# A change to a kernel

A Trainium2 kernel in Tile for eight cores. Each change is traced through the code before it is run; then its result is given, and at the end why.

## The inputs

From the reference program:

~~~python
D_MODEL = 1024
BATCH = 1
SEQ = 256
DEPTH = 1
MEM_LEN = 256
EPS = 1e-6
NEG_INF = -1e30
BIG = 1e30
GLA_HEADS = 4
GLA_DK = 64
GLA_DV = 128
GLA_RANK = 16
GLA_TAU = 16.0
GLA_CHUNK = 64
NSA_HEADS = 8
NSA_KV_GROUPS = 2
NSA_HPG = NSA_HEADS // NSA_KV_GROUPS
NSA_DH = 64
CMP_BLOCK = 32
CMP_STRIDE = 16
CMP_HIDDEN = 128
SLC_BLOCK = 64
SLC_TOPK = 16
WINDOW = 512
Q_BLOCK = 128
REL_BUCKETS = 32
REL_MAX_DIST = 2048
XA_HEADS = 4
XA_DH = D_MODEL // XA_HEADS
PEER_HEADS = 8
PEER_NKEYS = 128
PEER_EXPERTS = PEER_NKEYS * PEER_NKEYS
PEER_TOPK = 16
PEER_DKEY = 128
PEER_TOKEN_CHUNK = 128
IN_SIZES = (GLA_HEADS * GLA_DK, GLA_HEADS * GLA_DK, GLA_HEADS * GLA_DV, GLA_HEADS * GLA_DV, GLA_RANK,
            NSA_HEADS * NSA_DH,
            NSA_KV_GROUPS * NSA_DH, NSA_KV_GROUPS * NSA_DH,
            NSA_KV_GROUPS * NSA_DH, NSA_KV_GROUPS * NSA_DH,
            NSA_KV_GROUPS * NSA_DH, NSA_KV_GROUPS * NSA_DH,
            NSA_HEADS * 3)
IN_COLS = sum(IN_SIZES)
~~~

The reference program's inputs, by name, type and shape, before any split over the cores:

~~~text
x: bfloat16 [1, 256, 1024]
mem: bfloat16 [1, 256, 1024]
rel_bias: bfloat16 [32, 8]
norm_mix: bfloat16 [1, 1024]
w_in: bfloat16 [1, 1024, 2856]
gla_gate_w2: bfloat16 [1, 16, 256]
gla_gate_b: bfloat16 [1, 256]
gla_out_norm: bfloat16 [1, 128]
cmp_pos_k: bfloat16 [1, 32, 64]
cmp_pos_v: bfloat16 [1, 32, 64]
cmp_k_w1: bfloat16 [1, 2048, 128]
cmp_k_w2: bfloat16 [1, 128, 64]
cmp_v_w1: bfloat16 [1, 2048, 128]
cmp_v_w2: bfloat16 [1, 128, 64]
w_out: bfloat16 [1, 1024, 1024]
norm_xattn: bfloat16 [1, 1024]
norm_mem: bfloat16 [1, 1024]
xa_wq: bfloat16 [1, 1024, 1024]
xa_wk: bfloat16 [1, 1024, 1024]
xa_wv: bfloat16 [1, 1024, 1024]
xa_wo: bfloat16 [1, 1024, 1024]
norm_ffn: bfloat16 [1, 1024]
peer_wq: bfloat16 [1, 1024, 1024]
peer_subkeys: bfloat16 [1, 8, 2, 128, 64]
peer_down: bfloat16 [1, 16384, 1024]
peer_up: bfloat16 [1, 16384, 1024]
norm_final: bfloat16 [1024]
~~~

## The kernel

This version passes the check below. Parts that the changes do not touch are left out, as marked.

~~~python
import math
import numpy as np
import concourse.bass as bass
from concourse import mybir
F32 = mybir.dt.float32
F16 = mybir.dt.float16
BF16 = mybir.dt.bfloat16
U8 = mybir.dt.uint8
U32 = mybir.dt.uint32
ALU = mybir.AluOpType
ACT = mybir.ActivationFunctionType
AX = mybir.AxisListType
# ... lines 13 to 57 left out
def kernel(tc, ins, outs, debug=None):
# ... lines 59 to 67 left out
    dma = nc.sync.dma_start
# ... lines 69 to 78 left out
    ):
        def ps(dt=F32):
            n = 512 if dt == F32 else 1024
            return psp.tile([128, n], dt, name="bank", tag="bank")
# ... lines 83 to 87 left out
        def evac(out_ap, in_ap):
            _flip[0] ^= 1
            if _flip[0]:
                nc.vector.tensor_copy(out=out_ap, in_=in_ap)
            else:
                nc.scalar.copy(out=out_ap, in_=in_ap)
        def after(inst, prior):
            tc.add_manual_dep(inst.ins, prior.ins.name,
                              mybir.DependencyInfo(mybir.DependencyClass.Sync, mybir.DependencyReason.DATA), reason="load order")
        def follow(inst, prior):
            tc.add_manual_dep(inst.ins, prior.ins.name,
                              mybir.DependencyInfo(mybir.DependencyClass.NoSync, mybir.DependencyReason.DATA), reason="engine order")
# ... lines 100 to 108 left out
        dma(out=x_sb[:, 0, :], in_=xr[:, 0, :])
# ... lines 110 to 121 left out
        id16 = ka[:, 0:256].bitcast(F16)
        idb = ka[:, 256:512].bitcast(BF16)
# ... lines 124 to 128 left out
        iota = kb[:, 0:256].bitcast(BF16)
        selm = kb[:, 256:384].bitcast(BF16)
        maskt = kb[:, 384:640]
# ... lines 132 to 151 left out
        dma(out=wt[:, :, 320:336], in_=w_in[:, :, 1536:1552])
# ... lines 153 to 162 left out
        gw2 = cst.tile([16, 64], BF16, name="gw2")
        gdma(out=gw2[:], in_=ins["gla_gate_w2"][0][:, bass.ds(ghd64, 64)])
        gb = cst.tile([64, 1], BF16, name="gb")
        gdma(out=gb[:], in_=ins["gla_gate_b"][0][bass.ds(ghd64, 64)].unsqueeze(1))
        prow = cst.tile([16, 256], BF16, name="prow")
        gdma(out=prow[0:8, :], in_=ins["cmp_pos_k"][0].rearrange("(m l) d -> m (l d)", l=4))
        gdma(out=prow[8:16, :], in_=ins["cmp_pos_v"][0].rearrange("(m l) d -> m (l d)", l=4))
        gon = cst.tile([128, 64], BF16, name="gon")
        gdma(out=gon[:], in_=ins["gla_out_norm"][0][bass.ds(gown * 64, 64)].partition_broadcast(128))
        gdma(out=kb[:], in_=t_b[:, :])
        cw2 = cst.tile([128, 2, 64], BF16, name="cw2")
        for n, nm in enumerate(("k", "v")):
            gdma(out=cw2[:, n], in_=ins[f"cmp_{nm}_w2"][0])
        xq = wk.tile([128, 256], BF16, name="xq")
        xown = ins["x"][0].rearrange("(t r p) d -> r t p d", t=2, p=16)
        for j in range(4):
            for t in range(2):
                gdma(out=xq[32 * j + 16 * t:32 * j + 16 * t + 16, :],
                     in_=xown[bass.ds(gpid, 1), t, :, 256 * j:256 * j + 256])
        gf = cst.tile([128, 256], BF16, name="gf")
        for j in range(4):
            gdma(out=gf[32 * j:32 * j + 32, :], in_=ins["norm_final"][256 * j:256 * j + 256].partition_broadcast(32))
        skn = wk.tile([128, 16, 64], BF16, name="skn")
# ... lines 186 to 192 stand in the diff
        xwq = wts.tile([128, 8, 1024], BF16, name="xwq", offset=16384)
        xwqr = ins["xa_wq"][0].rearrange("(k p) c -> p k c", p=128)
        downT = wts.tile([128, 8, 16, 128], BF16, name="downT", offset=32768)
        ups = [wts.tile([128, 8, 1024], BF16, name="up%d" % n, offset=16384 * n) for n in range(2)]
        upr = ins["peer_up"][0].rearrange("(i p) d -> p i d", p=128)
        def load_up(prior):
            for b in range(4):
                d = dma(out=ups[b // 2][:, 4 * (b % 2):4 * (b % 2) + 4], in_=upr[:, 4 * b:4 * b + 4])
                after(d, prior)
        iotax = cst.tile([128, 128, 8], BF16, name="iotax")
        nc.gpsimd.tensor_copy(out=iotax[:], in_=iota.unsqueeze(2).to_broadcast([128, 128, 8]))
        iotak = cst.tile([128, 16, 16], BF16, name="iotak")
        nc.gpsimd.tensor_copy(out=iotak[:], in_=iota16.unsqueeze(2).to_broadcast([128, 16, 16]))
        def rstd_from(ms, out_ap, scale=1.0):
            l = tmp.tile([128, 2], F32, name="lnt")
            n = ms.shape[1]
            nc.scalar.activation(l[:, 0:n], ms, ACT.Ln, bias=eps[:], scale=scale)
            nc.scalar.activation(out_ap, l[:, 0:n], ACT.Exp, scale=-0.5)
        def norm_T(src, gi, dst, interleaved=False, behind=None):
            ss = tmp.tile([128, 2], F32, name="ss2")
            junk = sh.tile([128, 1024], F32, name="junk", offset=49248)
            for t in range(2):
                sq = nc.scalar.activation(junk[:], src[:, t, :], ACT.Square, accum_out=ss[:, t:t + 1])
                if behind is not None:
                    follow(sq, behind)
            rs = tmp.tile([128, 2], F32, name="rs2")
            rstd_from(ss[:], rs[:], 1.0 / 1024)
            hn = sh.tile([128, 2, 1024], F16, name="hn", offset=53344)
            for t in range(2):
                nc.vector.tensor_scalar(out=hn[:, t], in0=src[:, t, :], scalar1=rs[:, t:t + 1], scalar2=None, op0=ALU.mult)
            for kk in range(2):
                p = ps(F16)
                for k in range(4):
                    for t in range(2):
                        c = 4 * kk + k
                        blk = hn[:, t, c:1024:8] if interleaved else hn[:, t, c * 128:c * 128 + 128]
                        nc.tensor.transpose(p[:, k * 256 + t * 128:k * 256 + t * 128 + 128], blk, id16)
                for k in range(4):
                    o = dst[:, 4 * kk + k, :]
                    i = p[:, k * 256:k * 256 + 256]
                    g = gi[:, 4 * kk + k:4 * kk + k + 1]
                    if k % 2:
                        nc.scalar.mul(o, i, g)
                    else:
                        nc.vector.tensor_scalar(out=o, in0=i, scalar1=g, scalar2=None, op0=ALU.mult)
        g0T = cst.tile([128, 8], F32, name="g0T")
        gT = cst.tile([128, 3, 8], F32, name="gT")
        pg = ps(BF16)
        nc.tensor.transpose(pg[:, 0:8], g0row[:], idb[0:8, 0:8])
        nc.vector.tensor_copy(out=g0T[:], in_=pg[:, 0:8])
        hnT = sh.tile([128, 8, 256], F16, name="hnT", offset=35136)
        norm_T(x_sb, g0T, hnT)
        pr = ps()
        nc.tensor.matmul(pr[0:1, :], lhsT=relc[:], rhs=oh[:], start=True, stop=True)
        rrow = cst.tile([1, 512], BF16, name="rrow")
        nc.scalar.copy(out=rrow[:], in_=pr[0:1, :])
        dma(out=rdram[:, :], in_=rrow[:])
        hank = cst.tile([128, 384], BF16, name="hank")
        hsrc = bass.AP(tensor=rdram[:, :].tensor, offset=0, ap=[[1, 128], [1, 384]])
        dma(out=hank[:], in_=hsrc)
        cw1 = sh.tile([128, 2, 8, 2, 128], BF16, name="cw1", offset=14656)
        for n, nm in enumerate(("k", "v")):
            dma(out=cw1[:, n], in_=ins[f"cmp_{nm}_w1"][0].rearrange("(m p t) h -> p m t h", p=128, t=2))
        mem_sb = sh.tile([128, 2, 1024], BF16, name="mem_sb", offset=31040)
        dma(out=mem_sb[:], in_=ins["mem"][0].rearrange("(t p) d -> p t d", p=128))
        wkv = sh.tile([128, 2, 8, 128], BF16, name="wkv", offset=22848)
        dma(out=wkv[:, 0], in_=ins["xa_wk"][0].rearrange("(p k) c -> p k c", k=8))
        dma(out=wkv[:, 1], in_=ins["xa_wv"][0].rearrange("(p k) c -> p k c", k=8))
# ... lines 261 to 267 stand in the diff
            pg = ps(BF16)
            nc.tensor.transpose(pg[:, 0:16], grow[:], idb[0:16, 0:16])
            for two in range(2):
                nc.tensor.transpose(pg[:, 32 + 16 * two:48 + 16 * two], prow[:, two:256:2], idb[0:16, 0:16])
            nc.vector.tensor_copy(out=gT[:, 0:2], in_=pg[:, 0:16].rearrange("p (a b) -> p a b", a=2))
            nc.gpsimd.tensor_copy(out=gT[:, 2], in_=gmem[:])
            posT = cst.tile([128, 2, 2, 8], F16, name="posT")
            nc.vector.tensor_copy(out=posT[:], in_=pg[:, 32:64].rearrange("p (a b c) -> p a b c", a=2, b=2))
            return posT
        def projT(c0, c1):
            p = ps()
# ... lines 279 to 285 left out
        nc.scalar.copy(out=kwT[:], in_=p[0:64, 0:256])
        p = projT(0, 128)
        qk = sh.tile([64, 2, 256], F32, name="qk", offset=47200)
        nc.scalar.mul(qk[:, 0, :], p[0:64, 0:256], 0.125)
        nc.vector.tensor_copy(out=qk[:, 1, :], in_=p[64:128, 0:256])
        p = ps()
        nc.tensor.matmul(p[0:64, 0:256], lhsT=gw2[:], rhs=glrT[:], start=True, stop=True)
        gbf = cst.tile([64, 1], F32, name="gbf")
        nc.vector.tensor_copy(out=gbf[:], in_=gb[:])
        az = tmp.tile([64, 256], F32, name="az", bufs=1)
        nc.scalar.activation(az[:], p[0:64, 0:256], ACT.Abs, bias=gbf[:])
        zz = wk.tile([64, 256], F32, name="zz", tag="zz")
        nc.vector.tensor_scalar(out=zz[:], in0=p[0:64, 0:256], scalar1=gbf[:], scalar2=0.0, op0=ALU.add, op1=ALU.min)
        nc.scalar.activation(az[:], az[:], ACT.Exp, scale=-1.0)
        nc.scalar.activation(az[:], az[:], ACT.Ln, bias=1.0)
        nc.vector.tensor_tensor(out=zz[:], in0=zz[:], in1=az[:], op=ALU.subtract)
        bT = wk.tile([64, 256], F32, name="bT", tag="bT")
        ones = cst.tile([64, 256], F32, name="ones")
# ... lines 304 to 310 left out
        at = wk.tile([128, 3, 128], F16, name="at")
        nc.gpsimd.memset(at[:], 0.0)
        HALF = (128, 64, 32)
        fr = tmp.tile([64, 3, 256], F32, name="fr", bufs=1)
        for n, L in enumerate(HALF):
            hv = lambda a: a.rearrange("p (b h l) -> p b h l", h=2, l=L)
# ... lines 317 to 325 left out
        for n in range(2):
            for two in range(2):
                nc.gpsimd.tensor_copy(out=win[:, n, :, two, 15:16], in_=posT[:, two, n, :].unsqueeze(2))
                for g in range(4):
                    base = p[64 * two + 32 * n:64 * two + 32 * n + 32, g:g + 1]
                    src = bass.AP(tensor=base.tensor, offset=base.offset, ap=[list(base.ap[0]), [4, 8], [16, 15]])
# ... lines 332 to 334 left out
                    else:
                        nc.scalar.copy(out=o, in_=src)
        zn = sh.tile([128, 2, 323], F32, name="zn", offset=43328)
        v16 = sh.tile([128, 2, 320], F16, name="v16", offset=45920)
        for t in range(2):
            p = ps()
            for k in range(8):
                nc.tensor.matmul(p[:, 0:323], lhsT=hnT[:, k, 128 * t:128 * t + 128], rhs=wn[:, k, :], start=(k == 0), stop=(k == 7))
            nc.scalar.copy(out=zn[:, t, :], in_=p[:, 0:323])
            nc.vector.tensor_copy(out=v16[:, t, :], in_=p[:, 0:320])
        gates = wk.tile([128, 2, 3], F32, name="gates")
        nc.scalar.activation(gates[:], zn[:, :, 320:323], ACT.Exp, scale=-1.0)
        nc.vector.tensor_scalar(out=gates[:], in0=gates[:], scalar1=1.0, scalar2=None, op0=ALU.add)
        nc.vector.reciprocal(out=gates[:], in_=gates[:])
        nc.vector.tensor_tensor(out=gates[:, 0, 0:1], in0=gates[:, 0, 0:1], in1=any31, op=ALU.mult)
        o_sb = wk.tile([128, 2, 128], F16, name="o_sb")
        kinds = ((kwT, 256, 2), (ksT, 192, 1))
        lall = wk.tile([128, 2, 3], F32, name="lall")
        pes = []
        for t in range(2):
            nk = 128 * (t + 1)
            qs = nqT[:, 128 * t:128 * t + 128]
            pS = ps()
            for n, (kT, _, _) in enumerate(kinds):
                o = pS[:, 256 * n:256 * n + nk]
                nc.tensor.matmul(o, lhsT=jb, rhs=hank[:, 128 - 128 * t:256], start=(n == 0), stop=False, skip_group_check=True)
                nc.tensor.matmul(o, lhsT=qs, rhs=kT[:, 0:nk], start=False, stop=True, skip_group_check=True)
            nm = tmp.tile([128, 2], F32, name="nm")
            nc.vector.tensor_reduce(out=nm[:], in_=pS[:].rearrange("p (a b) -> p a b", a=2)[:, :, 0:nk], axis=AX.X, op=ALU.max, negate=True)
            pe = tmp.tile([128, 2, 256], F16, name="pe")
# ... lines 365 to 440 stand in the diff
                nc.tensor.matmul(p[:, 16 * n:16 * n + 16], lhsT=cw1[:, n, m // 2, m % 2, :], rhs=win[:, n, m // 2, m % 2, :],
                                 start=(n == 0 and m == 0), stop=(m == 15), skip_group_check=True)
        ca = tmp.tile([128, 2, 16], F32, name="ca")
        nc.vector.tensor_copy(out=ca[:], in_=p[:, 0:32].rearrange("p (a b) -> p a b", a=2))
        xx = tmp.tile([128, 2, 15], F32, name="cxx")
        nc.vector.tensor_tensor(out=xx[:], in0=ca[:, :, 0:15], in1=ca[:, :, 15:16].to_broadcast([128, 2, 15]), op=ALU.add)
        u = tmp.tile([128, 2, 15], F32, name="cu")
        nc.vector.tensor_tensor(out=u[:], in0=xx[:], in1=xx[:], op=ALU.mult)
        nc.vector.tensor_scalar(out=u[:], in0=u[:], scalar1=0.044715, scalar2=1.0, op0=ALU.mult, op1=ALU.add)
        nc.vector.tensor_tensor(out=u[:], in0=u[:], in1=xx[:], op=ALU.mult)
        nc.scalar.activation(u[:], u[:], ACT.Exp, scale=-2.0 * math.sqrt(2.0 / math.pi))
        nc.vector.tensor_scalar(out=u[:], in0=u[:], scalar1=1.0, scalar2=None, op0=ALU.add)
        nc.vector.reciprocal(out=u[:], in_=u[:])
        cg = tmp.tile([128, 2, 15], F16, name="cg")
        nc.vector.tensor_tensor(out=cg[:], in0=u[:], in1=xx[:], op=ALU.mult)
        p = ps()
# ... lines 457 to 459 left out
        p = ps()
        nc.tensor.matmul(p[0:15, 0:64], lhsT=cg[:, 1], rhs=cw2[:, 1, :], start=True, stop=True)
        vcm = wk.tile([15, 64], F16, name="vcm")
        nc.scalar.copy(out=vcm[:], in_=p[0:15, 0:64])
        pC = ps()
        for t in range(2):
            c0 = 31 if t else 159
            o = pC[:, 16 * t:16 * t + 15]
            nc.tensor.matmul(o, lhsT=jb, rhs=hank[:, c0:c0 + 16 * 14 + 1:16], start=(t == 0), stop=False, skip_group_check=True)
            nc.tensor.matmul(o, lhsT=nqT[:, 128 * t:128 * t + 128], rhs=kcT[:], start=False, stop=True, skip_group_check=True)
# ... lines 470 to 472 left out
        for t in range(2):
            nc.scalar.activation(pc[:, t, 0:15], pC[:, 16 * t:16 * t + 15], ACT.Exp, bias=nmc[:, t:t + 1], accum_out=lall[:, t, 0:1])
        gl = wk.tile([128, 2, 3], F32, name="gl")
        nc.vector.reciprocal(out=gl[:], in_=lall[:])
        nc.vector.tensor_tensor(out=gl[:], in0=gl[:], in1=gates[:], op=ALU.mult)
        pT = ps(F16)
        for t in range(2):
# ... lines 480 to 485 stand in the diff
            for n, (_, vo, _) in enumerate(kinds):
                for kt in range(t + 1):
                    nc.tensor.matmul(pO[:, 64 * n:64 * n + 64], lhsT=pts[:, n, kt, :], rhs=v16[:, kt, vo:vo + 64],
                                     start=(n == 0 and kt == 0), stop=(kt == t), skip_group_check=True)
            nc.tensor.matmul(pO[:, 128:192], lhsT=ptc[:, 128 * t:128 * t + 128], rhs=vcm[:], start=False, stop=True, skip_group_check=True)
            acc = tmp.tile([128, 64], F32, name="nacc")
# ... lines 492 to 497 stand in the diff
        oT = wk.tile([128, 256], F16, name="oT")
        nc.vector.tensor_copy(out=oT[:], in_=pT[:, 0:256])
        psend = wts.tile([128, 2, 1024], F16, name="psend", offset=2048)
        for t in range(2):
            for hf in range(2):
                p = ps()
                nc.tensor.matmul(p[:], lhsT=oT[:, 128 * t:128 * t + 128], rhs=wo2[:, 512 * hf:512 * hf + 512], start=True, stop=True)
                o = psend[:, t, 512 * hf:512 * hf + 512]
                if hf:
                    ps_copy = nc.scalar.copy(out=o, in_=p[:])
                else:
                    nc.vector.tensor_copy(out=o, in_=p[:])
        kvall = wk.tile([128, 8, 512], F16, name="kvall")
        def allgather(dst, src, pat, **kw):
            with tc.collective(replica_groups=GROUPS, shared_outs=[dst], sems=1, **kw) as cc:
                inc = cc.remote_dma_broadcast_einops(dst, src, remote_sem=cc.sems[0], repeat=pat)
                cc.wait_inc(cc.sems[0], inc, acquire=[dst])
        def alltoall(dst, src, pat):
# ... lines 516 to 566 stand in the diff
                for j in range(4):
                    nc.tensor.matmul(p[32 * j:32 * j + 32, 0:256], lhsT=lhs_of(k), rhs=w[:, k, 256 * j:256 * j + 256],
                                     start=(k == 0), stop=(k == 7))
            return p
        def local_rstd(h, nm):
            ss = tmp.tile([128, 1], F32, name="lss")
            jk = tmp.tile([128, 256], F32, name="ljk", bufs=1)
            nc.scalar.activation(jk[:], h[:], ACT.Square, accum_out=ss[:])
            p = ps()
            nc.tensor.matmul(p[:, 0:1], lhsT=bm, rhs=ss[:], start=True, stop=True)
            rs = tmp.tile([128, 1], F32, name="lrs")
            nc.vector.tensor_scalar(out=rs[:], in0=p[:, 0:1], scalar1=1e-6, scalar2=None, op0=ALU.add)
            nc.gpsimd.tensor_tensor(out=rs[:], in0=rs[:], in1=pw[:, 0:1], op=ALU.pow)
            return rs
        def transpose_local(src, dst, gi=None):
            p = ps(F16)
            for q in range(2):
                nc.tensor.transpose(p[:, 128 * q:128 * q + 128], src[:, 128 * q:128 * q + 128], id16)
            pv = p[:, 0:256].rearrange("p (q j t) -> p q j t", q=2, j=4)
            if gi is None:
                nc.vector.tensor_copy(out=dst[:], in_=p[:, 0:256].rearrange("p (q c) -> p q c", q=2))
            else:
                for q in range(2):
                    g = gT[:, gi, :].rearrange("p (j q) -> p q j", q=2)[:, q, :].unsqueeze(2).to_broadcast([128, 4, 32])
                    nc.vector.tensor_tensor(out=dst[:, q, :].rearrange("p (j t) -> p j t", j=4), in0=pv[:, q], in1=g, op=ALU.mult)
        def select_sum(parts):
            p = ps()
            for t in range(2):
                for j in range(4):
                    nc.tensor.matmul(p[32 * j:32 * j + 32, 0:256], lhsT=selm[:, 32 * t:32 * t + 32],
                                     rhs=parts[t][:, 256 * j:256 * j + 256], start=(t == 0), stop=(t == 1))
            return p
# ... lines 599 to 604 stand in the diff
        nc.vector.tensor_tensor(out=h1[:], in0=p[:, 0:256], in1=xq[:], op=ALU.add)
        hn2T = wk.tile([128, 2, 128], F16, name="hn2T", tag="kwT")
# ... lines 607 to 612 stand in the diff
        transpose_local(q16, qT)
        pS = ps()
        for q in range(2):
# ... lines 616 to 621 stand in the diff
        l = tmp.tile([128, 1], F32, name="xl")
        nc.scalar.activation(pe[:], pS[:, 0:256], ACT.Exp, bias=nm[:], accum_out=l[:])
        nc.vector.reciprocal(out=l[:], in_=l[:])
        pn = wk.tile([128, 256], F16, name="xpn", tag="xpn")
# ... lines 626 to 631 stand in the diff
            for mc in range(2):
                nc.tensor.matmul(pA[:, 32 * cidx:32 * cidx + 32], lhsT=kvall[:, cidx, 256 + 128 * mc:384 + 128 * mc],
                                 rhs=pnT[:, mc, 32 * h:32 * h + 32], start=(cidx == 0 and mc == 0), stop=(mc == 1), skip_group_check=True)
# ... lines 635 to 649 stand in the diff
            i = h2[32 * j:32 * j + 32, :]
            r = rs[32 * j:32 * j + 32, :]
            if j % 2:
                nc.scalar.mul(o, i, r)
            else:
                nc.vector.tensor_scalar(out=o, in0=i, scalar1=r, scalar2=None, op0=ALU.mult)
        hall = sh.tile([32, 8, 1024], F16, name="hall", offset=0)
        allgather(hall[:], hsend[:], "R p c -> S p R c")
# ... lines 658 to 663 stand in the diff
        scores = []
        for q in range(2):
            p = ps()
            for j in range(4):
                nc.tensor.matmul(p[32 * j:32 * j + 32, 0:256], lhsT=pqT[:, q, 32 * j:32 * j + 32], rhs=bd[:, 2 * j + q, :], start=True, stop=True)
            s = tmp.tile([128, 2, 128], F32, name="sk")
            nc.scalar.copy(out=s[:], in_=p[:, 0:256].rearrange("p (a b) -> p a b", a=2))
            scores.append(s)
        hT = sh.tile([128, 8, 256], F16, name="hT", offset=49152)
        for k in range(8):
            p = ps(F16)
            for r in range(8):
                nc.tensor.transpose(p[:, 32 * r:32 * r + 32], hall[:, r, 128 * k:128 * k + 128], id16[0:32, 0:32])
# ... lines 677 to 688 stand in the diff
                for k in range(8):
                    nc.tensor.matmul(p[:, 256 * ii:256 * ii + 256], lhsT=downT[:, k, i, :], rhs=hT[:, k, :],
                                     start=(ii == 0 and k == 0), stop=(k == 7), skip_group_check=True)
            nc.scalar.activation(gel[:, 2 * ib:2 * ib + 2, :].rearrange("p a b -> p (a b)"), p[:], ACT.Gelu_apprx_tanh)
        ge = tmp.tile([128, 2, 16], F32, name="gex", bufs=1)
        euler = cst.tile([128, 16], F32, name="euler")
        nc.gpsimd.memset(euler[:], math.e)
        tvs = wk.tile([128, 2, 16], F32, name="tvs")
        for q in range(2):
# ... lines 698 to 710 left out
            nc.vector.tensor_tensor(out=cand[:], in0=v[:, 0, :].unsqueeze(2).to_broadcast([128, 16, 16]),
                                    in1=v[:, 1, :].unsqueeze(1).to_broadcast([128, 16, 16]), op=ALU.add)
# ... lines 713 to 715 left out
            c2 = tmp.tile([128, 256], F32, name="cand2", bufs=1)
# ... lines 717 to 721 left out
            nc.vector.tensor_scalar(out=ge[:, q], in0=tv, scalar1=tv[:, 0:1], scalar2=None, op0=ALU.subtract)
# ... lines 723 to 728 left out
            eng = nc.vector if q else nc.gpsimd
            eq = tmp.tile([128, 2, 16, 16], BF16, name="eq")
            nc.vector.tensor_tensor(out=eq[:], in0=iotak[:].unsqueeze(1).to_broadcast([128, 2, 16, 16]),
                                    in1=abf[:].unsqueeze(2).to_broadcast([128, 2, 16, 16]), op=ALU.is_equal)
            eng.tensor_tensor(out=eq[:], in0=eq[:], in1=ixf[:].unsqueeze(3).to_broadcast([128, 2, 16, 16]), op=ALU.mult)
            nc.vector.tensor_reduce(out=ent[:, 0:2, q, :], in_=eq[:].rearrange("p h a k -> p h k a"), axis=AX.X, op=ALU.add)
        gl = tmp.tile([128, 2], F32, name="gsum")
        nc.vector.tensor_reduce(out=gl[:], in_=ge[:], axis=AX.X, op=ALU.add)
        nc.vector.reciprocal(out=gl[:], in_=gl[:])
        nc.vector.tensor_tensor(out=ent[:, 2], in0=ge[:], in1=gl[:].unsqueeze(2).to_broadcast([128, 2, 16]), op=ALU.mult)
        entT = wk.tile([128, 3, 32], F32, name="entT")
        nc.vector.transpose(out=entT[:].rearrange("p a b -> p (a b)"), in_=ent[:].rearrange("p a q k -> p (a q k)"))
        ent16 = wk.tile([128, 3, 32], BF16, name="ent16")
        nc.vector.tensor_copy(out=ent16[:], in_=entT[:])
        grecv = []
        for t in range(2):
            gsend = sh.tile([128, 8, 16, 16], BF16, name="gsend%d" % t, offset=16384 + 4096 * t)
            for half in range(2):
                c = 2 * t + half
                ohs = stg.tile([128, 2, 1024], BF16, name="dst")
# ... lines 749 to 765 stand in the diff
            gr = sh.tile([128, 8, 16, 16], BF16, name="grecv%d" % t, offset=24576 + 4096 * t)
            alltoall(gr[:], gsend[:], "R p S i t -> S p R i t")
            grecv.append(gr)
        act = sh.tile([128, 16, 2, 8, 16], BF16, name="act", offset=40960)
        yrecv = []
        for t in range(2):
            for ib in range(8):
                sl = slice(2 * ib, 2 * ib + 2)
                nc.vector.tensor_tensor(out=act[:, sl, t],
                                        in0=gel[:, sl, :].rearrange("p a (r t c) -> p a r t c", r=8, t=2)[:, :, :, t, :],
                                        in1=grecv[t][:].rearrange("p r i c -> p i r c")[:, sl], op=ALU.mult)
            py = [ps() for _ in range(2)]
# ... lines 778 to 781 left out
            ysend = sh.tile([128, 1024], BF16, name="ysend%d" % t, offset=53248 + 2048 * t)
            nc.vector.tensor_copy(out=ysend[:, 0:512], in_=py[0][:])
            nc.scalar.copy(out=ysend[:, 512:1024], in_=py[1][:])
            yr = sh.tile([128, 1024], BF16, name="yrecv%d" % t, offset=16384 + 2048 * t)
            alltoall(yr[:], ysend[:], "R (S p) c -> S (R p) c")
            yrecv.append(yr)
        p = select_sum([y[:] for y in yrecv])
        h3 = wk.tile([128, 256], F32, name="h3", tag="zz")
        nc.vector.tensor_tensor(out=h3[:], in0=p[:, 0:256], in1=h2[:], op=ALU.add)
        rs = local_rstd(h3, "c")
        h3g = wk.tile([128, 256], F32, name="h3g", tag="bT")
        nc.vector.tensor_tensor(out=h3g[:], in0=h3[:], in1=gf[:], op=ALU.mult)
        osend = wk.tile([32, 1024], BF16, name="osend", tag="hsend")
        for j in range(4):
            sl = slice(32 * j, 32 * j + 32)
            o = osend[:, 256 * j:256 * j + 256]
            if j == 3:
                nc.scalar.mul(o, h3g[sl, :], rs[sl, :])
            else:
                nc.vector.tensor_scalar(out=o, in0=h3g[sl, :], scalar1=rs[sl, :], scalar2=None, op0=ALU.mult)
# ... lines 802 to 806 left out
~~~

## The check

Each version is built for the chip and then run in the instruction-level simulator with its race detector on. The run must end, and the outputs must be finite and agree with the reference within bounds. A version can fail by a data race, a semaphore race, a deadlock, NaN or inf, wrong values, a read of memory that it has not written, or a refusal by the build. The simulator fills memory that was never written with NaN and refuses most reads of bytes that still belong to an earlier tile. Tile gives a tile its slot at its first write; tiles of one tag take their slots in the order in which the code first writes them, while other ready work may be reordered; a deadlock over slots is found when the kernel is built.

## Change 1, to the kernel above

~~~diff
--- before.py
+++ after.py
@@ -186,7 +186,10 @@
         dn = ins["peer_down"][0].rearrange("(i p) d -> p i d", p=128)
         dstage = {}
         def down_load(b):
-            dst = stg.tile([128, 2, 1024], BF16, name="dst")
+            if b in (3, 4, 5, 6):
+                dst = stg.tile([128, 2, 1024], BF16, name="dst")
+            else:
+                dst = sh.tile([128, 2, 1024], BF16, name="dst%d" % b, offset={0: 0, 1: 4096, 2: 8192, 7: 35136}[b])
             dstage[b] = dst
             return dma(out=dst[:], in_=dn[:, 2 * b:2 * b + 2])
         wo2 = wts.tile([128, 1024], BF16, name="wo2", offset=0)
@@ -261,7 +264,7 @@
         dma(out=skn[:], in_=ins["peer_subkeys"][0].rearrange("h f k d -> k (h f) d"))
         for h in range(2):
             dma(out=wo2[64 * h:64 * h + 64, :], in_=ins["w_out"][0][bass.ds(pid * 64 + 512 * h, 64), :])
-        for b in range(2):
+        for b in range(8):
             down_load(b)
         dma(out=xwq[:, 0:4], in_=xwqr[:, 0:4])
         def late_constants():
@@ -365,76 +368,6 @@
             for n, (_, _, gi) in enumerate(kinds):
                 nc.scalar.activation(pe[:, n, 0:nk], pS[:, 256 * n:256 * n + nk], ACT.Exp, bias=nm[:, n:n + 1], accum_out=lall[:, t, gi:gi + 1])
             pes.append(pe)
-        d3 = tmp.tile([64, 3, 256], F32, name="d3", bufs=1)
-        def centred(eng, out, blk, refpos):
-            bv = bT[:].rearrange("p (n b) -> p n b", b=blk)
-            eng.tensor_tensor(out=out.rearrange("p (n b) -> p n b", b=blk), in0=bv,
-                              in1=bv[:, :, refpos:refpos + 1].to_broadcast([64, 256 // blk, blk]), op=ALU.subtract)
-        dd = tmp.tile([64, 256], F32, name="dd", bufs=1)
-        ed = tmp.tile([64, 2, 256], F32, name="ed", bufs=1)
-        centred(nc.gpsimd, dd[:], 32, 16)
-        for n, L in enumerate(HALF):
-            nb = 128 // L
-            hv = lambda a_: a_.rearrange("p (b h l) -> p b h l", h=2, l=L)
-            bv, dv = hv(bT[:]), hv(d3[:, n])
-            ref = bv[:, :, 0, L - 1:L].to_broadcast([64, nb, L])
-            nc.vector.tensor_tensor(out=dv[:, :, 0], in0=ref, in1=bv[:, :, 0], op=ALU.subtract)
-            nc.vector.tensor_tensor(out=dv[:, :, 1], in0=bv[:, :, 1], in1=ref, op=ALU.subtract)
-        nc.scalar.activation(d3[:], d3[:], ACT.Exp, scale=1.0 / 16.0)
-        nc.vector.tensor_scalar(out=ed[:, 0], in0=dd[:], scalar1=1280.0, scalar2=None, op0=ALU.min)
-        nc.vector.tensor_scalar(out=ed[:, 1], in0=dd[:], scalar1=-1.0, scalar2=1280.0, op0=ALU.mult, op1=ALU.min)
-        edx = nc.scalar.activation(ed[:], ed[:], ACT.Exp, scale=1.0 / 16.0)
-        nc.vector.tensor_tensor(out=fr[:], in0=fr[:], in1=d3[:], op=ALU.mult)
-        nc.vector.tensor_tensor(out=ed[:], in0=ed[:], in1=qk[:], op=ALU.mult)
-        p = ps()
-        nc.tensor.matmul(p[:, 0:128], lhsT=fr[:, 0, 0:128], rhs=fr[:, 0, 128:256], start=True, stop=True)
-        nc.scalar.copy(out=at[:, 2, :], in_=p[:, 0:128])
-        p = ps()
-        zrow = cst.tile([1, 256], F16, name="zrow")
-        nc.gpsimd.memset(zrow[:], 0.0)
-        nc.tensor.matmul(p[:, 0:256], lhsT=zrow[:, 0:128], rhs=zrow[:], start=True, stop=False, skip_group_check=True)
-        def block(s0, t0, L, lhs, rhs, tile):
-            o = 128 * tile
-            nc.tensor.matmul(p[s0:s0 + L, o + t0:o + t0 + L], lhsT=lhs[:, o + s0:o + s0 + L], rhs=rhs[:, o + t0:o + t0 + L],
-                             start=False, stop=True, skip_group_check=True)
-        for m in range(4):
-            for t in range(2):
-                block(32 * m, 32 * m, 32, ed[:, 1], ed[:, 0], t)
-        for m in range(2):
-            for t in range(2):
-                block(64 * m, 64 * m + 32, 32, fr[:, 2], fr[:, 2], t)
-        for t in range(2):
-            block(0, 64, 64, fr[:, 1], fr[:, 1], t)
-        nc.vector.copy_predicated(out=at[:, 0:2, :].rearrange("p a b -> p (a b)"), mask=maskt, data=p[:, 0:256])
-        ptss = []
-        for t in range(2):
-            pe = pes[t]
-            pT = ps(F16)
-            for n in range(2):
-                for kt in range(t + 1):
-                    nc.tensor.transpose(pT[:, (2 * n + kt) * 128:(2 * n + kt) * 128 + 128], pe[:, n, 128 * kt:128 * kt + 128], id16)
-            pts = tmp.tile([128, 2, 2, 128], F16, name="pts")
-            nc.vector.tensor_copy(out=pts[:, :, 0:t + 1, :], in_=pT[:, 0:512].rearrange("p (a b c) -> p a b c", a=2, b=2)[:, :, 0:t + 1, :])
-            ptss.append(pts)
-        silu = wk.tile([128, 2, 64], F32, name="silu")
-        grz = zn[:, :, 64:128]
-        nc.scalar.activation(silu[:], grz, ACT.Exp, scale=-1.0)
-        nc.vector.tensor_scalar(out=silu[:], in0=silu[:], scalar1=1.0, scalar2=None, op0=ALU.add)
-        nc.vector.reciprocal(out=silu[:], in_=silu[:])
-        nc.gpsimd.tensor_tensor(out=silu[:], in0=silu[:], in1=grz, op=ALU.mult)
-        for t in range(2):
-            nc.gpsimd.tensor_tensor(out=silu[:, t, :], in0=silu[:, t, :], in1=gon[:], op=ALU.mult)
-        for t in range(2):
-            p = ps()
-            pairs = ((0, 0),) if t == 0 else ((2, 0), (1, 1))
-            for n, (a, tk) in enumerate(pairs):
-                nc.tensor.matmul(p[:, 0:192], lhsT=at[:, a, :], rhs=v16[:, tk, 0:192], start=(n == 0), stop=(n == len(pairs) - 1))
-            ss = tmp.tile([128, 1], F32, name="gss")
-            jk = tmp.tile([128, 128], F32, name="gjk", bufs=1)
-            nc.scalar.activation(jk[:].rearrange("p (a b) -> p a b", a=2), p[:, 0:256].rearrange("p (a b) -> p a b", a=2)[:, :, 0:64], ACT.Square, accum_out=ss[:])
-            rs = tmp.tile([128, 1], F32, name="grs")
-            rstd_from(ss[:], rs[:], 1.0 / 128)
-            nc.vector.scalar_tensor_tensor(out=o_sb[:, t, 0:64], in0=p[:, 0:64], scalar=rs[:], in1=silu[:, t, :], op0=ALU.mult, op1=ALU.mult)
         p = ps()
         for n in range(2):
             for m in range(16):
@@ -480,6 +413,76 @@
             nc.tensor.transpose(pT[0:15, 128 * t:128 * t + 128], pc[:, t, 0:15], id16)
         ptc = tmp.tile([15, 256], F16, name="ptc", bufs=1)
         nc.scalar.copy(out=ptc[:], in_=pT[0:15, 0:256])
+        d3 = tmp.tile([64, 3, 256], F32, name="d3", bufs=1)
+        def centred(eng, out, blk, refpos):
+            bv = bT[:].rearrange("p (n b) -> p n b", b=blk)
+            eng.tensor_tensor(out=out.rearrange("p (n b) -> p n b", b=blk), in0=bv,
+                              in1=bv[:, :, refpos:refpos + 1].to_broadcast([64, 256 // blk, blk]), op=ALU.subtract)
+        dd = tmp.tile([64, 256], F32, name="dd", bufs=1)
+        ed = tmp.tile([64, 2, 256], F32, name="ed", bufs=1)
+        centred(nc.gpsimd, dd[:], 32, 16)
+        for n, L in enumerate(HALF):
+            nb = 128 // L
+            hv = lambda a_: a_.rearrange("p (b h l) -> p b h l", h=2, l=L)
+            bv, dv = hv(bT[:]), hv(d3[:, n])
+            ref = bv[:, :, 0, L - 1:L].to_broadcast([64, nb, L])
+            nc.vector.tensor_tensor(out=dv[:, :, 0], in0=ref, in1=bv[:, :, 0], op=ALU.subtract)
+            nc.vector.tensor_tensor(out=dv[:, :, 1], in0=bv[:, :, 1], in1=ref, op=ALU.subtract)
+        nc.scalar.activation(d3[:], d3[:], ACT.Exp, scale=1.0 / 16.0)
+        nc.vector.tensor_scalar(out=ed[:, 0], in0=dd[:], scalar1=1280.0, scalar2=None, op0=ALU.min)
+        nc.vector.tensor_scalar(out=ed[:, 1], in0=dd[:], scalar1=-1.0, scalar2=1280.0, op0=ALU.mult, op1=ALU.min)
+        nc.scalar.activation(ed[:], ed[:], ACT.Exp, scale=1.0 / 16.0)
+        nc.vector.tensor_tensor(out=fr[:], in0=fr[:], in1=d3[:], op=ALU.mult)
+        ed_op = nc.vector.tensor_tensor(out=ed[:], in0=ed[:], in1=qk[:], op=ALU.mult)
+        p = ps()
+        nc.tensor.matmul(p[:, 0:128], lhsT=fr[:, 0, 0:128], rhs=fr[:, 0, 128:256], start=True, stop=True)
+        nc.scalar.copy(out=at[:, 2, :], in_=p[:, 0:128])
+        p = ps()
+        zrow = cst.tile([1, 256], F16, name="zrow")
+        nc.gpsimd.memset(zrow[:], 0.0)
+        nc.tensor.matmul(p[:, 0:256], lhsT=zrow[:, 0:128], rhs=zrow[:], start=True, stop=False, skip_group_check=True)
+        def block(s0, t0, L, lhs, rhs, tile):
+            o = 128 * tile
+            nc.tensor.matmul(p[s0:s0 + L, o + t0:o + t0 + L], lhsT=lhs[:, o + s0:o + s0 + L], rhs=rhs[:, o + t0:o + t0 + L],
+                             start=False, stop=True, skip_group_check=True)
+        for m in range(4):
+            for t in range(2):
+                block(32 * m, 32 * m, 32, ed[:, 1], ed[:, 0], t)
+        for m in range(2):
+            for t in range(2):
+                block(64 * m, 64 * m + 32, 32, fr[:, 2], fr[:, 2], t)
+        for t in range(2):
+            block(0, 64, 64, fr[:, 1], fr[:, 1], t)
+        nc.vector.copy_predicated(out=at[:, 0:2, :].rearrange("p a b -> p (a b)"), mask=maskt, data=p[:, 0:256])
+        ptss = []
+        for t in range(2):
+            pe = pes[t]
+            pT = ps(F16)
+            for n in range(2):
+                for kt in range(t + 1):
+                    nc.tensor.transpose(pT[:, (2 * n + kt) * 128:(2 * n + kt) * 128 + 128], pe[:, n, 128 * kt:128 * kt + 128], id16)
+            pts = tmp.tile([128, 2, 2, 128], F16, name="pts")
+            nc.vector.tensor_copy(out=pts[:, :, 0:t + 1, :], in_=pT[:, 0:512].rearrange("p (a b c) -> p a b c", a=2, b=2)[:, :, 0:t + 1, :])
+            ptss.append(pts)
+        silu = wk.tile([128, 2, 64], F32, name="silu")
+        grz = zn[:, :, 64:128]
+        nc.scalar.activation(silu[:], grz, ACT.Exp, scale=-1.0)
+        nc.vector.tensor_scalar(out=silu[:], in0=silu[:], scalar1=1.0, scalar2=None, op0=ALU.add)
+        follow(nc.vector.reciprocal(out=silu[:], in_=silu[:]), ed_op)
+        nc.gpsimd.tensor_tensor(out=silu[:], in0=silu[:], in1=grz, op=ALU.mult)
+        for t in range(2):
+            nc.gpsimd.tensor_tensor(out=silu[:, t, :], in0=silu[:, t, :], in1=gon[:], op=ALU.mult)
+        for t in range(2):
+            p = ps()
+            pairs = ((0, 0),) if t == 0 else ((2, 0), (1, 1))
+            for n, (a, tk) in enumerate(pairs):
+                nc.tensor.matmul(p[:, 0:192], lhsT=at[:, a, :], rhs=v16[:, tk, 0:192], start=(n == 0), stop=(n == len(pairs) - 1))
+            ss = tmp.tile([128, 1], F32, name="gss")
+            jk = tmp.tile([128, 128], F32, name="gjk", bufs=1)
+            gsq = nc.scalar.activation(jk[:].rearrange("p (a b) -> p a b", a=2), p[:, 0:256].rearrange("p (a b) -> p a b", a=2)[:, :, 0:64], ACT.Square, accum_out=ss[:])
+            rs = tmp.tile([128, 1], F32, name="grs")
+            rstd_from(ss[:], rs[:], 1.0 / 128)
+            nc.vector.scalar_tensor_tensor(out=o_sb[:, t, 0:64], in0=p[:, 0:64], scalar=rs[:], in1=silu[:, t, :], op0=ALU.mult, op1=ALU.mult)
         for t in range(2):
             pts = ptss[t]
             pO = ps()
@@ -492,6 +495,41 @@
             nc.vector.tensor_scalar(out=acc[:], in0=pO[:, 0:64], scalar1=gl[:, t, 2:3], scalar2=None, op0=ALU.mult)
             nc.vector.scalar_tensor_tensor(out=acc[:], in0=pO[:, 64:128], scalar=gl[:, t, 1:2], in1=acc[:], op0=ALU.mult, op1=ALU.add)
             nc.vector.scalar_tensor_tensor(out=o_sb[:, t, 64:128], in0=pO[:, 128:192], scalar=gl[:, t, 0:1], in1=acc[:], op0=ALU.mult, op1=ALU.add)
+        memT = sh.tile([128, 8, 256], F16, name="memT", offset=39232)
+        norm_T(mem_sb, gT[:, 2, :], memT, interleaved=True, behind=gsq)
+        kvs = wk.tile([128, 512], F16, name="kvs")
+        p = ps()
+        for k in range(8):
+            nc.tensor.matmul(p[:, 0:256], lhsT=wkv[:, 0, k, :], rhs=memT[:, k, :], start=(k == 0), stop=(k == 7))
+        evac(kvs[:, 0:256], p[:, 0:256])
+        p = ps()
+        for t in range(2):
+            for k in range(8):
+                nc.tensor.matmul(p[:, 128 * t:128 * t + 128], lhsT=memT[:, k, 128 * t:128 * t + 128], rhs=wkv[:, 1, k, :],
+                                 start=(t == 0 and k == 0), stop=(k == 7), skip_group_check=True)
+        evac(kvs[:, 256:512], p[:, 0:256])
+        _dn = [0]
+        def down_evac(i, o, p):
+            if i >= 4:
+                evac(o, p)
+            else:
+                nc.scalar.copy(out=o, in_=p)
+        def down_tiles(count):
+            for b in range(_dn[0], _dn[0] + count):
+                dst = dstage[b]
+                for ii in range(2):
+                    p = ps(BF16)
+                    for k in range(8):
+                        nc.tensor.transpose(p[:, 128 * k:128 * k + 128], dst[:, ii, 128 * k:128 * k + 128], idb)
+                    down_evac(2 * b + ii, downT[:, :, 2 * b + ii, :], p[:].rearrange("p (k e) -> p k e", k=8))
+            _dn[0] += count
+        bd = wk.tile([128, 8, 256], BF16, name="bd")
+        nc.gpsimd.memset(bd[:], 0.0)
+        p = ps(BF16)
+        for h in range(8):
+            nc.tensor.transpose(p[:, 128 * h:128 * h + 128], skn[:, 2 * h:2 * h + 2, :].rearrange("p a b -> p (a b)"), idb)
+        nc.vector.tensor_copy(out=bd[0:64, :, 0:128], in_=p[0:64, :].rearrange("p (h k) -> p h k", h=8))
+        nc.vector.tensor_copy(out=bd[64:128, :, 128:256], in_=p[64:128, :].rearrange("p (h k) -> p h k", h=8))
         pT = ps(F16)
         for t in range(2):
             nc.tensor.transpose(pT[:, 128 * t:128 * t + 128], o_sb[:, t, :], id16)
@@ -516,51 +554,12 @@
             with tc.collective(replica_groups=GROUPS, shared_outs=[dst], sems=1) as cc:
                 inc = cc.remote_dma_broadcast_einops(dst, src, remote_sem=cc.sems[0], rearrange=pat)
                 cc.wait_inc(cc.sems[0], inc, acquire=[dst])
-        _dn = [0]
-        def down_evac(i, o, p):
-            if i >= 4:
-                evac(o, p)
-            else:
-                nc.scalar.copy(out=o, in_=p)
-        def down_tiles(count):
-            for b in range(_dn[0], _dn[0] + count):
-                dst = dstage[b]
-                for ii in range(2):
-                    p = ps(BF16)
-                    for k in range(8):
-                        nc.tensor.transpose(p[:, 128 * k:128 * k + 128], dst[:, ii, 128 * k:128 * k + 128], idb)
-                    down_evac(2 * b + ii, downT[:, :, 2 * b + ii, :], p[:].rearrange("p (k e) -> p k e", k=8))
-            _dn[0] += count
+        down_tiles(3)
         prec = wts.tile([128, 2, 1024], F16, name="prec", offset=6144)
         alltoall(prec[:], psend[:], "R (S p) t c -> S (R p) t c")
         xwq_dma = dma(out=xwq[:, 4:8], in_=xwqr[:, 4:8])
         after(xwq_dma, ps_copy)
-        memT = sh.tile([128, 8, 256], F16, name="memT", offset=39232)
-        norm_T(mem_sb, gT[:, 2, :], memT, interleaved=True, behind=edx)
-        kvs = wk.tile([128, 512], F16, name="kvs")
-        p = ps()
-        for k in range(8):
-            nc.tensor.matmul(p[:, 0:256], lhsT=wkv[:, 0, k, :], rhs=memT[:, k, :], start=(k == 0), stop=(k == 7))
-        evac(kvs[:, 0:256], p[:, 0:256])
-        p = ps()
-        for t in range(2):
-            for k in range(8):
-                nc.tensor.matmul(p[:, 128 * t:128 * t + 128], lhsT=memT[:, k, 128 * t:128 * t + 128], rhs=wkv[:, 1, k, :],
-                                 start=(t == 0 and k == 0), stop=(k == 7), skip_group_check=True)
-        evac(kvs[:, 256:512], p[:, 0:256])
         allgather(kvall[:], kvs[:], "R p f -> S p R f", stream="kv")
-        down_tiles(2)
-        bd = wk.tile([128, 8, 256], BF16, name="bd")
-        nc.gpsimd.memset(bd[:], 0.0)
-        p = ps(BF16)
-        for h in range(8):
-            nc.tensor.transpose(p[:, 128 * h:128 * h + 128], skn[:, 2 * h:2 * h + 2, :].rearrange("p a b -> p (a b)"), idb)
-        nc.vector.tensor_copy(out=bd[0:64, :, 0:128], in_=p[0:64, :].rearrange("p (h k) -> p h k", h=8))
-        nc.vector.tensor_copy(out=bd[64:128, :, 128:256], in_=p[64:128, :].rearrange("p (h k) -> p h k", h=8))
-        xwo = sh.tile([128, 8, 1024], BF16, name="xwo", offset=0)
-        xwo_dma = dma(out=xwo[:], in_=ins["xa_wo"][0].rearrange("(k p) c -> p k c", p=128))
-        pwq = sh.tile([128, 8, 1024], BF16, name="pwq", offset=16384)
-        pwq_dma = dma(out=pwq[:], in_=ins["peer_wq"][0].rearrange("(k p) c -> p k c", p=128))
         def col_proj(lhs_of, w):
             p = ps()
             for k in range(8):
@@ -599,6 +598,10 @@
         p = select_sum([prec[:, 0, :], prec[:, 1, :]])
         h1f = wk.tile([128, 256], F16, name="h1f", tag="glrT")
         h1f_op = nc.vector.tensor_tensor(out=h1f[:], in0=p[:, 0:256], in1=xq[:], op=ALU.add)
+        xwo = sh.tile([128, 8, 1024], BF16, name="xwo", offset=0)
+        xwo_dma = dma(out=xwo[:], in_=ins["xa_wo"][0].rearrange("(k p) c -> p k c", p=128))
+        pwq = sh.tile([128, 8, 1024], BF16, name="pwq", offset=16384)
+        pwq_dma = dma(out=pwq[:], in_=ins["peer_wq"][0].rearrange("(k p) c -> p k c", p=128))
         after(xwo_dma, h1f_op)
         after(pwq_dma, h1f_op)
         h1 = wk.tile([128, 256], F32, name="h1")
@@ -607,6 +610,7 @@
         transpose_local(h1f, hn2T, 0)
         rs = local_rstd(h1f, "a")
         p = col_proj(lambda k: hn2T[:, k % 2, 32 * (k // 2):32 * (k // 2) + 32], xwq)
+        down_tiles(1)
         q16 = wk.tile([128, 256], F16, name="q16", tag="nqT")
         nc.vector.tensor_scalar(out=q16[:], in0=p[:, 0:256], scalar1=rs[:], scalar2=1.0 / 16.0, op0=ALU.mult, op1=ALU.mult)
         qT = wk.tile([128, 2, 128], F16, name="qT", tag="ksT")
@@ -616,6 +620,7 @@
             for h in range(4):
                 nc.tensor.matmul(pS[32 * h:32 * h + 32, 0:256], lhsT=qT[:, q, 32 * h:32 * h + 32], rhs=kvall[:, 2 * h + q, 0:256],
                                  start=(q == 0), stop=(q == 1))
+        down_tiles(1)
         nm = tmp.tile([128, 1], F32, name="xnm")
         nc.vector.tensor_reduce(out=nm[:], in_=pS[:, 0:256], axis=AX.X, op=ALU.max, negate=True)
         pe = wk.tile([128, 256], F32, name="xpe", tag="bT")
@@ -626,6 +631,7 @@
         nc.vector.tensor_scalar(out=pn[:], in0=pe[:], scalar1=l[:], scalar2=None, op0=ALU.mult)
         pnT = wk.tile([128, 2, 128], F16, name="xpnT", tag="xpnT")
         transpose_local(pn, pnT)
+        down_tiles(1)
         pA = ps()
         for cidx in range(8):
             h = cidx // 2
@@ -635,15 +641,15 @@
         xoT = wk.tile([128, 8, 32], F16, name="xoT")
         nc.vector.tensor_copy(out=xoT[:], in_=pA[:, 0:256].rearrange("p (r t) -> p r t", r=8))
         p = col_proj(lambda k: xoT[:, k, :], xwo)
+        down_tiles(1)
         h2f = wk.tile([128, 256], F16, name="h2f", tag="xpn")
         h2f_op = nc.vector.tensor_tensor(out=h2f[:], in0=p[:, 0:256], in1=h1[:], op=ALU.add)
-        for b in range(2, 4):
-            after(down_load(b), h2f_op)
         h2 = wk.tile([128, 256], F32, name="h2")
         nc.vector.tensor_tensor(out=h2[:], in0=p[:, 0:256], in1=h1[:], op=ALU.add)
         rs = local_rstd(h2f, "b")
         hn3T = wk.tile([128, 2, 128], F16, name="hn3T", tag="xpnT")
         transpose_local(h2f, hn3T, 1)
+        down_tiles(1)
         hsend = wk.tile([32, 1024], F16, name="hsend", tag="hsend")
         for j in range(4):
             o = hsend[:, 256 * j:256 * j + 256]
@@ -658,6 +664,7 @@
         p = col_proj(lambda k: hn3T[:, k % 2, 32 * (k // 2):32 * (k // 2) + 32], pwq)
         pq16 = wk.tile([128, 256], F16, name="pq16")
         pq_copy = nc.scalar.mul(pq16[:], p[:, 0:256], rs[:])
+        load_up(pq_copy)
         pqT = wk.tile([128, 2, 128], F16, name="pqT")
         transpose_local(pq16, pqT)
         ent = wk.tile([128, 3, 2, 16], F32, name="ent")
@@ -677,12 +684,6 @@
             nc.scalar.mul(hT[:, k, :], p[:, 0:256], gT[:, 1, k:k + 1])
         gel = sh.tile([128, 16, 256], BF16, name="gel", offset=32768)
         for ib in range(8):
-            if ib >= 2:
-                down_tiles(1)
-                if ib + 2 < 8:
-                    down_load(ib + 2)
-                if ib + 2 == 7:
-                    load_up(pq_copy)
             p = ps()
             for ii in range(2):
                 i = 2 * ib + ii
@@ -749,17 +750,15 @@
                 ov = ohs[:].rearrange("p a (i t) -> p a i t", t=8)
                 def per_t(n):
                     return ent16[:, n, 8 * c:8 * c + 8].unsqueeze(1).to_broadcast([128, 128, 8])
-                nc.vector.tensor_tensor(out=ov[:, 0], in0=iotax[:], in1=per_t(0), op=ALU.is_equal)
                 nc.vector.tensor_tensor(out=ov[:, 1], in0=iotax[:], in1=per_t(1), op=ALU.is_equal)
-                if half == 0:
-                    for tt in range(8):
-                        nc.scalar.mul(ov[:, 0, :, tt], ov[:, 0, :, tt], entT[:, 2, 8 * c + tt:8 * c + tt + 1])
-                else:
-                    nc.vector.tensor_tensor(out=ov[:, 0], in0=ov[:, 0], in1=per_t(2), op=ALU.mult)
+                ow = ohs[:, 0, :].rearrange("p (t i) -> p t i", t=8)
+                for tt in range(8):
+                    nc.vector.tensor_scalar(out=ow[:, tt], in0=iota, scalar1=entT[:, 0, 8 * c + tt:8 * c + tt + 1],
+                                            scalar2=entT[:, 2, 8 * c + tt:8 * c + tt + 1], op0=ALU.is_equal, op1=ALU.mult)
                 for b in range(2):
                     p = ps()
                     for tt in range(4):
-                        nc.tensor.matmul(p[:, 128 * tt:128 * tt + 128], lhsT=ov[:, 1, :, 4 * b + tt], rhs=ov[:, 0, :, 4 * b + tt],
+                        nc.tensor.matmul(p[:, 128 * tt:128 * tt + 128], lhsT=ov[:, 1, :, 4 * b + tt], rhs=ow[:, 4 * b + tt],
                                          start=(tt == 0), stop=(tt == 3), skip_group_check=True)
                     o = gsend[:].rearrange("p c i t -> p (c i) t")[:, :, 8 * half + 4 * b:8 * half + 4 * b + 4]
                     nc.scalar.copy(out=o, in_=p[:].rearrange("p (t i) -> p i t", t=4))
~~~

### Trace

1. The hunks, in order.
 - `down_load`: b = 3..6 stay on `stg` tag `dst`. b = 0, 1, 2, 7 become `sh` tiles `dst0`, `dst1`, `dst2`, `dst7` at 0, 4096, 8192, 35136.
 - `range(2)` becomes `range(8)`: all eight loads are issued early.
 - The decay/`at`/`ptss`/`silu`/`o_sb[..0:64]` block moves behind the compressed-attention block. `edx` goes; `ed_op` and `gsq` are new, with a `follow` on the silu reciprocal.
 - `memT`, `kvs`, `bd` and the `down_tiles` definition move ahead of `oT`.
 - `down_tiles(3)` precedes the `prec` exchange; `down_tiles(2)` goes; `xwo` and `pwq` move behind `h1f_op`.
 - Five single `down_tiles(1)` calls go into the cross-attention chain. The two late `down_load` calls, and the loads, tiles and `load_up` in the `ib` loop, go. `load_up(pq_copy)` follows `pq_copy`.
 - The one-hot build of plane 0 changes layout to (t i) and uses `tensor_scalar` with two pointer scalars.

2. Tile count. The calls are 3 + 1 + 1 + 1 + 1 + 1 = 8, and `_dn` runs 0→3→4→5→6→7→8. The first call reads `dstage[0..2]`, the middle ones 3, 4, 5, 6, and the last reads `dstage[7]`. `downT[:, :, 2 * b + ii, :]` is filled for i = 0..15 before the `ib` loop reads i = 0..15. All of `downT` has a writer.

3. Does a new `sh` tile overlap something with a later first write that its own readers need? Each dst is 2·1024·2 = 4096 bytes, so the ranges are 0–4096, 4096–8192, 8192–12288 and 35136–39232. `hnT` is 8·256·2 = 4096 bytes at 35136, exactly the range of `dst7`. `mem_sb` ends at 31040 + 4096 = 35136 and `memT` starts at 39232, so both only touch it. `cw1` starts at 14656, above `dst2`.
 The printed lines do not show who holds 0–14656 early. Sizes that fit are those of `wt` and of `wn` (8·323·2 = 5168, padded to 5184). Such tiles are inputs loaded before the down loads. The declaration lines are left out, so this fit is not proof.

4. `down_load(7)` stands before the `hnT` reads in `projT` and the `zn` loop. Could the load overwrite live activations? `hnT` is first written by `norm_T` before it, and its release depends on all its accessors, the later matmuls included. The `dst7` DMA must therefore wait for that release. Those matmuls need `hnT`, `wt` and `wn`, none of which waits on `dst7`. No cycle forms; the same holds for `dst0..2` over the early inputs.

5. The end of those ranges. `xwo` covers 0–16384, and its first write now comes after `down_tiles(3)` in code, so it waits for the transposes of `dst0..2`, which need nothing from `xwo`. `pwq` covers 16384–32768 over `cw1`, `wkv` and `mem_sb`; their readers come earlier. `gel` covers 32768–40960 over `dst7` and `memT`. The last transposes of `dst7` stand before `hsend`, well before the first Gelu, so the range is free in time.

6. The `stg` ring. Its depth is in left-out lines. The old code needed two slots. With two: `dst` 3 and 4 load at once, 5 waits for the transposes of 3, and 6 for those of 4. The transposes of 3 follow `col_proj(..., xwq)` on the PE. Does the load of `xwq[:, 0:4]`, written after `down_load(5)`, get stuck behind it? A tile gets its slot at first write, and other ready work may pass, so the `xwq` load need not wait. Order within the tag is 3, 4, 5, 6, then `ohs`, matching the consumption order. With more slots the wait vanishes. This place depends on the scheduler but shows no cycle.

7. The moved attention block. Variables: `pT` is reassigned in the `ptss` loop only after `ptc` is copied from the old one, and a fresh `pT = ps(F16)` follows for `o_sb`. `gl`, `vcm`, `pc` and `kinds` are not rebound. `p` is reallocated at each use. `pes` holds two `pe` tiles and `ptss` two `pts`, as before. `lall` columns 1 and 2 are written by the score loop before `reciprocal(out=gl[:], in_=lall[:])`, and column 0 by the `pC` Exp. The accumulation chain on the zeroed bank keeps its order: `zrow` with `start=True`, then adds, then `copy_predicated`.

8. The ordering edges. `follow(reciprocal, ed_op)` joins two Vector instructions with `ed_op` earlier in code. `behind=gsq` joins Scalar Squares of `norm_T` to an earlier Scalar Square. Neither points forward, and the data edges remain tracked. Removing `edx` leaves no use of the name.

9. The memory projection ahead of `oT`. `memT` needs `mem_sb` and `gT[:, 2]`, and the projection matmuls need `wkv`, all written earlier. `junk` (49248–53344) and `hn` (53344–57440) are retaken after the first `norm_T`. `qk` at 47200–49248 stops where `junk` starts. `kvs` is written before `allgather(kvall[:], kvs[:]...)`. `bd` is zeroed, then its two diagonal blocks copied, before the scores. Clean.

10. PSUM across the inserted `down_tiles(1)` calls. `p` inside the function is local, so the outer `p` from `col_proj` survives for `q16` and `h2f`. At most one outer bank, or `pS`, is held while two transposed tiles pass through, each evacuated on its own. Does a 1-bank-per-`ps` rule hold? 1024 bf16 = 2048 bytes, one bank, with innermost runs of 128, even and aligned, which the Trainium skill's PSUM page requires for 2-byte transposes. No bank is shared between live tiles.

11. `load_up(pq_copy)`. `ups[0]` covers `wts` 0–16384 over `wo2`, `psend` and `prec`; `ups[1]` covers 16384–32768 over `xwq`. All readers stand before `pq_copy`: the output projection, the exchange, `select_sum` and the query projection. `downT` starts at 32768, untouched.

12. The one-hot. `iota` is 256 bytes as 128 bf16; `ow` is `[128, 8, 128]`. Each tt writes 128 elements of plane 0: tt = 0, 3, 7 give 0–127, 384–511, 896–1023, all 1024 covered. Columns are 8c + tt, from 0 to 31. Both scalars are F32, and the Vector page of the Trainium skill asks that two `[P, 1]` scalars share a dtype. Equality on integers up to 127 is exact in bf16 and fp32. The value is the gate weight, rounded once to bf16 as output. Plane 1 still uses the (i t) view, written before the matmul; rhs `ow[:, 4 * b + tt]` addresses the same t as lhsT. The `kb` bytes under `iota` remain live, since `selm` from the same tile serves the last `select_sum`.

13. Weighing. No printed line yields a race, unwritten read or value change. The riskiest access is the early DMA into `dst7` over `hnT`, closed by the release that depends on all of `hnT`'s accessors. What remains is the unseen occupancy of 0–12288 and the `stg` depth, where a slot deadlock would be the failure. The forecast is a pass.

Verdict before the run: it passes the check (chance of passing: 80 in 100).

### Result

The version passed the check.

## Why change 1 passed

A near version deadlocked:

~~~text
concourse.bass_interp.DeadlockException: Deadlock detected!
Tile xwo_751 (needed by I-752, InstDMACopy from kernel.py::564) is waiting for a slot of tag 'offset=0 bytes=16384 bufs=1 align_bytes=32' of pool 'sh' (bufs=1); live tiles on the bytes of that tag's free slots: dst5_266, dst6_268.
If tiles on the same bytes must be live at the same time, give one of them other bytes, for example with offset= or a larger ring window.
Core 0, ins I-924, InstMatmult from kernel.py::571 deadlocked waiting for instruction I-752, InstDMACopy from kernel.py::564 to complete in instruction I-924
[cut]
~~~

From that version to this one:

~~~diff
--- before.py
+++ after.py
@@ -187,8 +187,8 @@
         dstage = {}
         def down_load(b):
-            if b < 4:
+            if b in (3, 4, 5, 6):
                 dst = stg.tile([128, 2, 1024], BF16, name="dst")
             else:
-                dst = sh.tile([128, 2, 1024], BF16, name="dst%d" % b, offset=(0, 4096, 8192, 35136)[b - 4])
+                dst = sh.tile([128, 2, 1024], BF16, name="dst%d" % b, offset={0: 0, 1: 4096, 2: 8192, 7: 35136}[b])
             dstage[b] = dst
             return dma(out=dst[:], in_=dn[:, 2 * b:2 * b + 2])
@@ -555,5 +555,5 @@
                 inc = cc.remote_dma_broadcast_einops(dst, src, remote_sem=cc.sems[0], rearrange=pat)
                 cc.wait_inc(cc.sems[0], inc, acquire=[dst])
-        down_tiles(2)
+        down_tiles(3)
         prec = wts.tile([128, 2, 1024], F16, name="prec", offset=6144)
         alltoall(prec[:], psend[:], "R (S p) t c -> S (R p) t c")
@@ -561,8 +561,4 @@
         after(xwq_dma, ps_copy)
         allgather(kvall[:], kvs[:], "R p f -> S p R f", stream="kv")
-        xwo = sh.tile([128, 8, 1024], BF16, name="xwo", offset=0)
-        xwo_dma = dma(out=xwo[:], in_=ins["xa_wo"][0].rearrange("(k p) c -> p k c", p=128))
-        pwq = sh.tile([128, 8, 1024], BF16, name="pwq", offset=16384)
-        pwq_dma = dma(out=pwq[:], in_=ins["peer_wq"][0].rearrange("(k p) c -> p k c", p=128))
         def col_proj(lhs_of, w):
             p = ps()
@@ -603,4 +599,8 @@
         h1f = wk.tile([128, 256], F16, name="h1f", tag="glrT")
         h1f_op = nc.vector.tensor_tensor(out=h1f[:], in0=p[:, 0:256], in1=xq[:], op=ALU.add)
+        xwo = sh.tile([128, 8, 1024], BF16, name="xwo", offset=0)
+        xwo_dma = dma(out=xwo[:], in_=ins["xa_wo"][0].rearrange("(k p) c -> p k c", p=128))
+        pwq = sh.tile([128, 8, 1024], BF16, name="pwq", offset=16384)
+        pwq_dma = dma(out=pwq[:], in_=ins["peer_wq"][0].rearrange("(k p) c -> p k c", p=128))
         after(xwo_dma, h1f_op)
         after(pwq_dma, h1f_op)
@@ -666,5 +666,4 @@
         pq_copy = nc.scalar.mul(pq16[:], p[:, 0:256], rs[:])
         load_up(pq_copy)
-        down_tiles(1)
         pqT = wk.tile([128, 2, 128], F16, name="pqT")
         transpose_local(pq16, pqT)
~~~

`xwo` takes `sh` bytes 0–16384, so every down tile placed there must be transposed before `col_proj(lambda k: xoT[:, k, :], xwo)`. In this version the tiles at 0, 4096 and 8192 are b = 0, 1, 2, and `down_tiles(3)` transposes all three before `prec`, with nothing they need coming from `xwo`.

The near version used `offset=(0, 4096, 8192, 35136)[b - 4]`, putting b = 4, 5, 6 there. With `down_tiles(2)` and then single calls, tile 4 was transposed after `transpose_local(pn, pnT)`, but 5 and 6 only after the `xwo` projection. The message agrees: `xwo_751` waits for a slot, the live tiles are `dst5_266` and `dst6_268` (not dst4), and matmul I-924 waits for the copy I-752. The cycle closes through the banks: every matmul of that projection reads `xwo`, so its bank is first written only after the copy, and the banks of those transposes share tag `bank` and come after it in the code.

The rule is the message's (a tile waits while its bytes are live) joined with the stated first-write order of one tag. It is found at build, so no program results.

`dst7` at 35136 is consumed before `hsend`, ahead of any `gel` write. One `down_tiles(3)` and five `down_tiles(1)` calls still cover all eight tiles.

On a chip. No chip run of this version is shown, and a pass in the simulator leaves that open.

The trace in hindsight. Step 5 decided it: the transposes of `dst0..2` stand in code before `xwo` is written and "need nothing from `xwo`". In the near version the transposes of `dst5` and `dst6` read nothing from `xwo` either, but they stood behind the matmuls that do. Step 13 ranked `dst7` over `hnT` as the riskiest access, while the near run shows the bytes under `xwo` were the sharper place; it did keep a slot deadlock as the remaining doubt. Step 10 checked bank use but not that bank order could tie late transposes to the projection.

Steps 3 and 6 rested on left-out lines: the holders of 0–14656 and the depth of `stg`. "The old code needed two slots" is a guess. The pass settles that neither deadlocks in this build; it does not reveal the depth.

To carry over. When early loads are staged in bytes that a later weight tile takes, check for each staged tile that its last reader comes in code before the first use of that weight, counting the calls one by one.
